# A change to a kernel

A Trainium2 kernel in raw Bass. Each change is traced through the code before it is run; then its result is given, and at the end why.

## The inputs

From the reference program:

~~~python
D_MODEL = 2048
BATCH = 1
SEQ = 256
DEPTH = 2
DIFF_HEADS = 8
DIFF_QK_DIM = 64
DIFF_V_DIM = 128
DIFF_WIDTH = DIFF_HEADS * DIFF_V_DIM
MLA_HEADS = 8
MLA_Q_RANK = 512
MLA_KV_RANK = 512
MLA_NOPE_DIM = 128
MLA_ROPE_DIM = 64
MLA_V_DIM = 128
MLA_WIDTH = MLA_HEADS * MLA_V_DIM
MIX_WIDTH = DIFF_WIDTH + MLA_WIDTH
IN_SIZES = (
    DIFF_HEADS * 2 * DIFF_QK_DIM,
    DIFF_HEADS * 2 * DIFF_QK_DIM,
    DIFF_WIDTH,
    DIFF_WIDTH,
    MLA_Q_RANK,
    MLA_KV_RANK,
    MLA_ROPE_DIM,
    MLA_WIDTH,
)
IN_WIDTH = sum(IN_SIZES)
ROPE_THETA = 10000.0
NUM_BUCKETS = 32
MAX_DISTANCE = 128
BLOCK_Q = 128
EPS = 1e-6
NEG_INF = -1e30
DEPTH_2 = 1
SSM_HEAD_DIM = 64
SSM_HEADS = D_MODEL // SSM_HEAD_DIM
D_SSM = SSM_HEADS * SSM_HEAD_DIM
SSM_GROUPS = 8
HEADS_PER_GROUP = SSM_HEADS // SSM_GROUPS
D_STATE = 128
CONV_WIDTH = 4
SSD_CHUNK = 128
D_XBC = D_SSM + 2 * SSM_GROUPS * D_STATE
ATT_HEAD_DIM = 128
ATT_HEADS = D_MODEL // ATT_HEAD_DIM
D_ATT = ATT_HEADS * ATT_HEAD_DIM
def setup_inputs(seed=0):
    out = dict(first_inputs(seed))
    for name, value in second_inputs(seed + 1).items():
        if name != "x":
            out[name + "_2"] = value
    return out
def setup_inputs(seed=0):
    import zlib
    import numpy as np
    out = dict(_drawn_inputs(seed))
    spreads = {}
    factors = {'diff_subln_g': 5.012, 'mla_q_norm_g': 8.0, 'mla_kv_norm_g': 8.0, 'conv_b_2': 5.491}
    for name, (base, spread) in spreads.items():
        noise = np.random.default_rng([zlib.crc32(name.encode()), seed]).standard_normal(out[name].shape)
        drawn = base * np.exp(spread * noise) if base else spread * noise
        out[name] = __import__('jax').numpy.asarray(drawn.astype(out[name].dtype))
    for name, factor in factors.items():
        out[name] = (out[name] * factor).astype(out[name].dtype)
    return out
~~~

## The kernel

This version passes the check below. Parts that the changes do not touch are left out, as marked.

~~~python
import itertools
import math
from contextlib import ExitStack
import concourse.bass as bass
from concourse import mybir
F32 = mybir.dt.float32
F32R = mybir.dt.float32r
ALU = mybir.AluOpType
ACT = mybir.ActivationFunctionType
P = 128
D = 2048
S = 256
T = S // P
DEPTH = 2
UNIT = 512
KC = 2
CHUNK = KC * UNIT
RING = 4
KT = D // P
# ... lines 20 to 23 left out
MH, NOPE, ROPE, MV = 8, 128, 64, 128
# ... lines 25 to 28 left out
SH, SG, HPG, SN = 32, 8, 4, 128
# ... lines 30 to 35 left out
C_G, C_QG, C_KVG, C_SUB, C_LAM, C_INIT = 0, 16, 20, 24, 152, 408
C_N = 410
B_PRE, B_MLP, B_SSM, B_CW, B_CB, B_DTB, B_AL, B_DS = 0, 16, 32, 48, 176, 208, 240, 272
B_N = 304
ROWS = ((0, P, P), (P, 3 * P, 0))
def unit_order():
# ... lines 42 to 59 left out
    yield ("up", 0), UC
    for g in range(1, GROUPS):
        yield ("up", g), UC
        yield from ((("down", g - 1, i), GT // KC) for i in range(4))
    yield from ((("down", GROUPS - 1, i), GT // KC) for i in range(4))
UNITS = {}
N_CHUNKS = 0
# ... lines 67 to 75 stand in the diff
    for key, n in sizes:
        out[key] = at
        at += n
# ... lines 79 to 93 left out
def build(nc, x, layer_c, w_in, w_uq, w_ukv, w_out, rel_table, block_c, rows_c, w_in_2,
          w_out_2, w_up, w_down, c_ident, c_tri, c_mask, c_bucket, c_rope, out):
    with ExitStack() as ctx:
        def sb(name, shape, dt=F32):
            return ctx.enter_context(nc.sbuf_tensor(name, shape, dt))
        def sem(name):
            return ctx.enter_context(nc.semaphore(name))
        pe, act, dve, pool, sp = nc.tensor, nc.scalar, nc.vector, nc.gpsimd, nc.sync
# ... lines 102 to 109 stand in the diff
        ident = sb("ident", [P, P])
        tri = sb("tri", [P, P])
        ones = sb("ones", [P, P])
        masks = sb("masks", [P, 2, S])
        minus_half = sb("minus_half", [P, 1])
        lc = sb("lc", [P, C_N])
        bc = sb("bc", [P, B_N])
        rope = sb("rope", [P, T, 2, ROPE])
        ARENA = 21 * 1024
        arena = sb("arena", [P, ARENA])
        stat = sb("stat", [P, 128])
        def cut(at, *shape):
            n = math.prod(shape)
            assert at + n <= ARENA, (at, n)
            ap = arena[:, at:at + n]
            if len(shape) == 2:
                return ap.rearrange("p (a b) -> p a b", b=shape[1])
            if len(shape) == 3:
                return ap.rearrange("p (a b c) -> p a b c", b=shape[1], c=shape[2])
# ... lines 129 to 136 stand in the diff
            sem(n) for n in ("ld_x", "ld_table", "ld_const", "ld_layer", "ld_bias"))
        ld_gain, vec_out, stored = sem("ld_gain"), sem("vec_out"), sem("stored")
        rounded, split, used = sem("rounded"), sem("split"), sem("used")
        evac_a, evac_v = sem("evac_a"), sem("evac_v")
        turned, turned_hi, turned_lo = sem("turned"), sem("turned_hi"), sem("turned_lo")
        squares, meaned, powered, diagonal = (
            sem("squares"), sem("meaned"), sem("powered"), sem("diagonal"))
        act_step, dve_step = sem("act_step"), sem("dve_step")
        consts_set, bias_made, bias_act, bias_dve = (
            sem("consts_set"), sem("bias_made"), sem("bias_act"), sem("bias_dve"))
        lam_in, lam_exp = sem("lam_in"), sem("lam_exp")
        scored, maxed, exped, weighed, p_turned, p_copied, applied = (
            sem(n) for n in ("scored", "maxed", "exped", "weighed", "p_turned", "p_copied", "applied"))
        o_squared, finished, out_turned, moved_hi, moved_lo = (
            sem(n) for n in ("o_squared", "finished", "out_turned", "moved_hi", "moved_lo"))
        gate_a, gate_ready = sem("gate_a"), sem("gate_ready")
        kr_turned, kr_back, roped, rope_turned, rope_act, rope_dve = (
            sem(n) for n in ("kr_turned", "kr_back", "roped", "rope_turned", "rope_act", "rope_dve"))
        dt_turned, dt_step, dt_exp, dt_ready, dt_summed, dt_sums_out = (
            sem(n) for n in ("dt_turned", "dt_step", "dt_exp", "dt_ready", "dt_summed", "dt_sums_out"))
        xs_turned, xs_copied, z_gate = sem("xs_turned"), sem("xs_copied"), sem("z_gate")
        cb_made, rows_made, decayed, scan_exp, masked, scan_x, scan_y, y_made = (
# ... lines 159 to 165 stand in the diff
        vec = cut(1024, DH, 512)
        bias = cut(19456, DH, S)
        diags = cut(18176, 4, P)
# ... lines 169 to 172 left out
        kr = cut(13 * 1024 + 256, T, ROPE)
        krd = cut(13 * 1024 + 512, T, 2 * ROPE)
        kr_f = cut(13 * 1024 + 768, S)
# ... lines 176 to 187 left out
        qkT2 = cut(4 * 1024, 32, S)
# ... lines 189 to 191 left out
        dt_f = cut(16896, S)
# ... lines 193 to 196 left out
        dA = cut(A + 4 * n2, T, SH)
        acs = cut(A + 5 * n2, 3, SH)
        aneg = cut(A + 7 * n2, SH)
        xbc = cut(4 * 1024, 32, S)
# ... lines 201 to 203 left out
        dec = cut(G + 1024, HPG, 3 * P)
        xdt = cut(G + 2560, T, HPG, HD)
        yb = cut(G + 3072, T, HPG * HD)
# ... lines 207 to 213 stand in the diff
        ss2 = stat[:, 8:10]
        r1, r_keep, r2 = stat[:, 40:42], stat[:, 42:44], stat[:, 44:46]
        def head_stats(e, maps):
# ... lines 217 to 223 left out
        size, landed_at, slot_sum = [CHUNK] * N_CHUNKS, [0] * N_CHUNKS, [0] * RING
        for key, (_, c0, n) in UNITS.items():
# ... lines 226 to 230 left out
        def sp_program():
# ... lines 232 to 234 left out
            def slot_free(c):
                if c >= RING:
                    sp.wait_ge(split, c - RING + 1)
            def load(c, src, n, k):
                slot_free(c)
                dst = raw[:, c % RING, 0:k * n].rearrange("p (k n) -> p k n", k=k)
                sp.dma_start(dst, src.rearrange("(k p) n -> p k n", p=P)).then_inc(landed[c % RING], 32)
            def unit(key, w, col):
                _, c0, n = UNITS[key]
                for j in range(n):
                    load(c0 + j, w[j * KC * P:(j + 1) * KC * P, col:col + UNIT], UNIT, KC)
            def low_rank(key, w, c_at, c_n, h0, hn):
                _, c0, n = UNITS[key]
                for j in range(n):
                    s = (c0 + j) % RING
                    slot_free(c0 + j)
                    for k in range(KC):
                        dst = raw[:, s, k * UNIT:(k + 1) * UNIT].rearrange("p (h c) -> p h c", h=hn)
                        r0 = (j * KC + k) * P
                        sp.dma_start(dst, w[r0:r0 + P, h0:h0 + hn, c_at:c_at + c_n]).then_inc(landed[s], 16)
            for l in range(DEPTH):
# ... lines 256 to 260 left out
                c0 = UNITS["kr", l][1]
# ... lines 262 to 294 left out
            def down(g):
                for i in range(4):
                    unit(("down", g, i), w_down[g * UNIT:(g + 1) * UNIT, :], i * UNIT)
            unit(("up", 0), w_up, 0)
            for g in range(1, GROUPS):
                unit(("up", g), w_up, g * UNIT)
                down(g - 1)
            down(GROUPS - 1)
# ... lines 303 to 315 stand in the diff
                    for kk in range(KC):
                        k = j * KC + kk
# ... lines 318 to 324 stand in the diff
                            pe.matmul(o, wh, al, start=False, stop=False, skip_group_check=True)
# ... lines 326 to 334 stand in the diff
                    for kk in range(KC):
                        k = j * KC + kk
                        wh, wl = w_hi[:, s, kk * UNIT:(kk + 1) * UNIT], w_lo[:, s, kk * UNIT:(kk + 1) * UNIT]
# ... lines 338 to 359 stand in the diff
                    ins.then_inc(used, 1)
            def turn(phase, kp, src, bank, before, scaled=True):
# ... lines 362 to 364 left out
                for kk in range(2):
                    for t in range(T):
                        k = 2 * kp + kk
                        o = pa[:, bank, kk * S + t * P:kk * S + (t + 1) * P]
# ... lines 369 to 409 left out
            for l in range(DEPTH):
# ... lines 411 to 426 left out
                pe.wait_ge(evac_a, OUT_A["kr", l])
                pe.wait_ge(evac_v, OUT_V["kr", l])
# ... lines 429 to 465 left out
                def latent_hook(j):
                    if j == 0:
                        pe.wait_ge(evac_v, OUT_V["kr", l])
# ... lines 469 to 503 left out
                pe.wait_ge(evac_a, OUT_A["vb", l, 1])
                pe.wait_ge(evac_v, OUT_V["vb", l, 1])
# ... lines 506 to 534 left out
                row_unit(("o_mla", l, 0), a_hi, a_lo, 8, o_mla_hook)
                for i in range(1, 4):
                    row_unit(("o_mla", l, i), a_hi, a_lo, 8)
# ... lines 538 to 542 left out
            have_turned("pre", 0)
            def pre_hook(j):
                if j + 3 < UC:
# ... lines 546 to 554 stand in the diff
            pe.wait_ge(evac_v, OUT_V["v2", 3])
            def dil_score(h):
                g = head_no("dil", 0, h)
                pe.wait_ge(maxed, g)
                q, k = qkT2[:, h, :], qkT2[:, AH + h, :]
                pe.matmul(pa[:, 0, 0:P], q[:, 0:P], k[:, 0:P], start=True, stop=True)
                pe.matmul(pa[:, 0, P:3 * P], q[:, P:S], k[:, 0:S], start=True, stop=True).then_inc(scored, 1)
            def dil_slot(slot):
                for h, (score_at, turn_at, apply_at) in enumerate(DIL_AT):
# ... lines 564 to 574 left out
            pe.wait_ge(evac_v, OUT_V["dt",])
# ... lines 576 to 580 left out
            def turn_x(i):
                b = i % 2
                pe.wait_ge(evac_a, OUT_A["conv", i // 2])
# ... lines 584 to 613 left out
            def scan_score(g):
                b_g, c_g = xbc[:, 16 + g, :], xbc[:, 24 + g, :]
                if g == 0:
                    pe.wait_ge(evac_a, OUT_A["conv", 7])
# ... lines 618 to 661 left out
            for i in range(1, 4):
                row_unit(("o_ssm", i), a_hi, a_lo)
# ... lines 664 to 667 left out
            def mlp_hook(j):
# ... lines 669 to 671 left out
                    have_turned("mlp", j + 1)
            def down(g):
                b = g % 2
# ... lines 675 to 683 stand in the diff
            n_step = 0
            def step(ins):
                nonlocal n_step
                n_step += 1
                ins.then_inc(act_step, 1)
                act.wait_ge(act_step, n_step)
            def no_hook(j):
                pass
            def round_chunk(c):
                if c >= N_CHUNKS:
                    return
                s = c % RING
                act.wait_ge(landed[s], landed_at[c])
                if c >= RING:
# ... lines 698 to 721 stand in the diff
                if gain is None:
                    act.copy(a_hi[:, a0 + 2 * kp:a0 + 2 * kp + 2, :],
                             pa[:, bank, :].rearrange("p (k s) -> p k s", k=2)).then_inc(turned_hi, 1)
                    return
                for kk in range(2):
                    k = 2 * kp + kk
                    ins = act.activation(a_hi[:, a0 + k, :], pa[:, bank, kk * S:(kk + 1) * S], ACT.Copy,
                                         scale=gain[:, k:k + 1])
                ins.then_inc(turned_hi, 1)
            def square(dst, src, total):
                return act.activation(dst, src, ACT.Square, accum_out=total)
            def exp_step(g, e, maps, scores):
                _, neg, den, _ = head_stats(e, maps)
# ... lines 735 to 741 left out
            def p_copy(g):
# ... lines 743 to 745 left out
                act.copy(pt_s, pa[:, 2, 0:3 * P]).then_inc(p_copied, 1)
            def move_hi(g, ot, dst):
                act.wait_ge(out_turned, g + 1)
                act.copy(dst, ot).then_inc(moved_hi, 1)
            diff_ot, mla_ot, tail_ot = pa[:, 3, S:2 * S], pa[:, 1, 0:S], pa[:, 2, 0:S]
            for dst, src in ((bucket[0:33, :], c_bucket), (table[0:32, :], rel_table)):
                act.dma_start(dst, src).then_inc(ld_table, 16)
            for dst, src in ((tri[:, :], c_tri), (masks[:, :, :], c_mask), (bc[:, :], block_c),
                             (rope[:, :, :, :], c_rope)):
                act.dma_start(dst, src).then_inc(ld_const, 16)
            for h in range(0, DH, 2):
                act.wait_ge(bias_made, h + 1)
                act.copy(vec[:, h, :], pa[:, h % 4, :]).then_inc(bias_act, 1)
# ... lines 759 to 765 left out
            for l in range(DEPTH):
# ... lines 767 to 782 left out
                act.wait_ge(evac_v, OUT_V["va_za", l, 3])
                act.wait_ge(evac_a, OUT_A["va_za", l, 3])
# ... lines 785 to 810 left out
                act.wait_ge(evac_a, OUT_A["c", l, 1])
# ... lines 812 to 818 left out
                def latent_hook(j):
                    if j == 0:
                        act.wait_ge(kr_turned, l + 1)
                        act.copy(kr, pa[:, 3, 0:T * ROPE].rearrange("p (t c) -> p t c", t=T)).then_inc(kr_back, 1)
# ... lines 823 to 829 left out
                def rope_out():
                    act.wait_ge(rope_turned, l + 1)
                    act.copy(qrT[:, 0:2, :], pa[:, 0, :].rearrange("p (a s) -> p a s", a=2))
                    act.copy(krT, pa[:, 2, 0:S]).then_inc(rope_act, 1)
# ... lines 834 to 838 left out
                act.wait_ge(evac_v, OUT_V["zb", l, 1])
                act.wait_ge(evac_a, OUT_A["zb", l, 1])
# ... lines 841 to 856 left out
                for i in range(4):
                    unit(("o_mla", l, i), none_out, lambda j: mla_slot(16 + j) if i == 0 else None, late=i == 3)
                    c = slice(i * UNIT, (i + 1) * UNIT)
                    act.wait_ge(evac_v, OUT_V["o_mla", l, i])
# ... lines 861 to 868 left out
            pre_col = bc[:, B_PRE:B_PRE + KT]
            for kp in range(3):
                turn_hi("pre", kp, kp % 2, pre_col)
            def pre_hook(j):
# ... lines 873 to 879 stand in the diff
                for h, (score_at, turn_at, apply_at) in enumerate(DIL_AT):
                    g = head_no("dil", 0, h)
# ... lines 882 to 887 left out
            unit(("dt",), none_out, late=True)
            act.wait_ge(dt_step, 3)
            act.activation(aneg, bc[:, B_AL:B_AL + SH], ACT.Exp)
            act.activation(v1, v1, ACT.Exp).then_inc(dt_exp, 1)
            act.wait_ge(evac_a, OUT_A["z2", 3])
            act.wait_ge(evac_v, OUT_V["z2", 3])
# ... lines 894 to 896 left out
            def conv_slot(slot):
                if slot % 2 == 0 and 2 <= slot <= 16:
                    i = (slot - 2) // 2
                    act.wait_ge(xs_turned, i + 1)
                    act.copy(xs[:, :, 2 * P * i:2 * P * (i + 1)],
                             pa[:, i % 2, :].rearrange("p (t c) -> p t c", t=T)).then_inc(xs_copied, 1)
                if slot >= 24:
# ... lines 904 to 910 stand in the diff
                unit(("conv", i), silu_out, lambda j: conv_slot(UC * (i - 4) + j) if i >= 4 else None)
            def scan_slot(slot):
                for g, (score_at, apply_at) in enumerate(SCAN_AT):
                    if slot == apply_at:
                        act.wait_ge(y_gated, g + 1)
                        for t in range(T):
                            ins = square(ysq, yb[:, t, :], stat[:, 28 + t:29 + t])
                            if t == 0:
                                step(ins)
# ... lines 920 to 932 left out
            for i in range(4):
                unit(("o_ssm", i), none_out, ssm_hook if i == 0 else no_hook, late=i == 3)
                c = slice(i * UNIT, (i + 1) * UNIT)
                act.wait_ge(evac_v, OUT_V["o_ssm", i])
# ... lines 937 to 943 left out
            mlp_col = bc[:, B_MLP:B_MLP + KT]
            for kp in range(4):
                turn_hi("mlp", kp, kp, mlp_col)
            def mlp_hook(j):
                if j + 4 < UC:
# ... lines 949 to 968 stand in the diff
                    unit(("down", g, i), none_out)
            up(0)
            for g in range(1, GROUPS):
                up(g)
                down(g - 1)
            down(GROUPS - 1)
            act.wait_ge(evac_v, OUT_V["down", GROUPS - 1, 3])
# ... lines 976 to 981 left out
        def dve_program():
            n_step = n_mean = 0
            def step(ins):
                nonlocal n_step
                n_step += 1
                ins.then_inc(dve_step, 1)
                dve.wait_ge(dve_step, n_step)
            def no_hook(j):
                pass
            def split_chunk(c):
                if c >= N_CHUNKS:
                    return
                s = c % RING
                dve.wait_ge(rounded, c + 1)
# ... lines 996 to 1023 stand in the diff
                if gain is None:
                    hi = a_hi[:, a0 + 2 * kp:a0 + 2 * kp + 2, :]
                    dve.tensor_tensor(a_lo[:, a0 + 2 * kp:a0 + 2 * kp + 2, :],
                                      pa[:, bank, :].rearrange("p (k s) -> p k s", k=2), hi.bitcast(F32),
                                      ALU.subtract).then_inc(turned_lo, 1)
                    return
                for kk in range(2):
                    k = 2 * kp + kk
                    ins = dve.scalar_tensor_tensor(a_lo[:, a0 + k, :], pa[:, bank, kk * S:(kk + 1) * S],
                                                   gain[:, k:k + 1], a_hi[:, a0 + k, :].bitcast(F32),
                                                   ALU.mult, ALU.subtract)
                ins.then_inc(turned_lo, 1)
            def power(ss, width):
                nonlocal n_mean
                n_mean += 1
                dve.tensor_scalar(ss, ss, 1.0 / width, EPS, ALU.mult, ALU.add).then_inc(meaned, 1)
# ... lines 1040 to 1050 left out
            def max_step(g, e, maps, scores, mask, scale, busy):
                mx, neg, _, _ = head_stats(e, maps)
# ... lines 1053 to 1062 left out
            def reciprocal_step(g, e, maps):
                _, _, den, rec = head_stats(e, maps)
                dve.wait_ge(exped, g + 1)
                step(dve.reciprocal(rec, den))
            def move_lo(g, ot, lo, hi):
                dve.wait_ge(moved_hi, g + 1)
                dve.tensor_tensor(lo, ot, hi.bitcast(F32), ALU.subtract).then_inc(moved_lo, 1)
# ... lines 1070 to 1083 left out
            for l in range(DEPTH):
                dve.wait_ge(ld_layer, 16 * (l + 1))
                for i in range(2):
                    at = C_LAM + 128 * i
# ... lines 1088 to 1091 left out
                step(dve.tensor_tensor(stat[:, 62:63], stat[:, 61:62], stat[:, 60:61], ALU.subtract))
                dve.tensor_tensor(stat[:, 62:63], stat[:, 62:63], lc[:, C_INIT:C_INIT + 1], ALU.subtract)
                g_col = lc[:, C_G:C_G + KT]
# ... lines 1095 to 1099 left out
                for i in range(4):
                    unit(("qk", l, i), cols_out(qkT[:, 4 * i + 2:4 * i + 4, :]), qk_hook if i == 0 else no_hook)
                if l == 0:
                    dve.wait_ge(ld_bias, 16)
# ... lines 1104 to 1111 stand in the diff
                    za = tok[:, t, 1024:2048].rearrange("p (h v) -> p h v", h=DH)
                    gain = lc[:, C_SUB:C_SUB + DV].unsqueeze(1).to_broadcast([P, DH, DV])
                    ins = dve.scalar_tensor_tensor(za, za, lc[:, C_INIT + 1:C_INIT + 2], gain, ALU.mult, ALU.mult)
                step(ins)
                def diff_slot(slot):
                    for h, (score_at, turn_at, apply_at, move_at) in enumerate(DIFF_AT):
                        g = head_no("diff", l, h)
                        if slot == score_at:
                            max_step(g, 0, 2, sc[0], bias[:, h, :], DQK ** -0.5, g - 1)
                            reciprocal_step(g, 0, 2)
                            *_, rec = head_stats(0, 2)
# ... lines 1123 to 1150 left out
                dve.wait_ge(evac_v, OUT_V["c", l, 1])
# ... lines 1152 to 1171 left out
                dve.wait_ge(evac_a, OUT_A["uq_rope", l])
                dve.wait_ge(evac_v, OUT_V["uq_rope", l])
# ... lines 1174 to 1225 left out
                for i in range(4):
                    unit(("o_mla", l, i), add_out(xres, i), lambda j: mla_slot(16 + j) if i == 0 else None,
                         late=i == 3)
                    if l == DEPTH - 1:
# ... lines 1230 to 1232 left out
                        dve.wait_ge(evac_v, OUT_V["o_mla", l, i])
# ... lines 1234 to 1243 left out
            for _ in range(2):
                step(dve.tensor_tensor(ss2, ss2, r_keep, ALU.mult))
            power(ss2, D)
            step(dve.tensor_tensor(r1, r_keep, r2, ALU.mult))
            make_diags(2)
            pre_col = bc[:, B_PRE:B_PRE + KT]
            for kp in range(3):
                turn_lo("pre", kp, kp % 2, pre_col)
            def pre_hook(j):
                if j + 3 < UC:
                    turn_lo("pre", j + 3, (j + 3) % 2, pre_col)
                if j == UC - 1:
# ... lines 1256 to 1262 stand in the diff
                for h, (score_at, turn_at, apply_at) in enumerate(DIL_AT):
                    g = head_no("dil", 0, h)
                    if slot == score_at:
                        max_step(g, h % 2, 1, sc2[h % 2], masks[:, 1, :], AD ** -0.5, g - 2 if h else g - 1)
                        reciprocal_step(g, h % 2, 1)
                    if slot == apply_at:
                        dve.wait_ge(applied, g + 1)
                        *_, rec = head_stats(h % 2, 1)
                        o = pa[:, 3, 0:2 * P].rearrange("p (t v) -> p t v", t=2)
                        for t in range(T):
                            ins = dve.tensor_scalar(v2t[:, t, h * AD:(h + 1) * AD], o[:, t, :], rec[:, t:t + 1], None,
                                                    ALU.mult)
# ... lines 1275 to 1282 stand in the diff
                n_dt += 1
                ins.then_inc(dt_step, 1)
                dve.wait_ge(dt_step, n_dt)
            unit(("dt",), dt_out, late=True)
            dve.wait_ge(dt_turned, 1)
            step(dve.tensor_copy(dt, pa[:, 3, 0:T * SH].rearrange("p (t c) -> p t c", t=T)))
            dt_chain(dve.tensor_tensor(dt, dt, bc[:, B_DTB:B_DTB + SH].unsqueeze(1).to_broadcast([P, T, SH]),
                                       ALU.add))
# ... lines 1291 to 1293 left out
            dt_chain(dve.tensor_scalar(v2, v1, 2.0, None, ALU.add))
# ... lines 1295 to 1304 left out
            dve.scalar_tensor_tensor(dA, dt, -1.0, aneg.unsqueeze(1).to_broadcast([P, T, SH]), ALU.mult,
                                     ALU.mult).then_inc(dt_ready, 1)
            def dt_sums():
                dve.wait_ge(dt_summed, 1)
                dve.tensor_copy(acs[:, 0, :], pa[:, 3, 0:SH])
                step(dve.tensor_copy(acs[:, 2, :], pa[:, 3, SH:2 * SH]))
                dve.tensor_tensor(acs[:, 1, :], acs[:, 0, :], pa[:, 3, 2 * SH:3 * SH],
                                  ALU.subtract).then_inc(dt_sums_out, 1)
            def conv_slot(slot):
                if slot == 19:
                    dt_sums()
# ... lines 1316 to 1326 stand in the diff
                        step(ins)
                        for f in range(4):
# ... lines 1329 to 1335 stand in the diff
            def scan_slot(slot):
                for g, (score_at, apply_at) in enumerate(SCAN_AT):
                    if slot == apply_at:
                        dve.wait_ge(scan_y, g + 1)
                        dve.tensor_tensor(yb, yb, pa[:, 3, :].rearrange("p (t c) -> p t c", t=T),
                                          ALU.add).then_inc(y_made, 1)
# ... lines 1342 to 1351 left out
                    if slot == score_at:
# ... lines 1353 to 1359 left out
                        for r in range(HPG):
                            h = g * HPG + r
                            for blk, t in ((0, 0), (1, 1), (2, 1)):
                                at = (r % 2) * S + t * P
# ... lines 1364 to 1379 left out
            for i in range(4):
# ... lines 1381 to 1384 left out
                dve.wait_ge(evac_v, OUT_V["o_ssm", i])
# ... lines 1386 to 1392 left out
            for n in range(2 * T):
                t, c = n // 2, slice(n % 2 * (D // 2), (n % 2 + 1) * (D // 2))
                dve.scalar_tensor_tensor(xres[:, t, c], tmp[:, t, c], stat[:, 42 + t:43 + t], xres[:, t, c],
                                         ALU.mult, ALU.add).then_inc(x_half, 1)
# ... lines 1397 to 1400 left out
            mlp_col = bc[:, B_MLP:B_MLP + KT]
            for kp in range(4):
                turn_lo("mlp", kp, kp, mlp_col)
            def mlp_hook(j):
                if j + 4 < UC:
                    turn_lo("mlp", j + 4, (j + 4) % 4, mlp_col)
                if j == UC - 2:
# ... lines 1408 to 1419 stand in the diff
            def down(g):
                for i in range(4):
                    unit(("down", g, i), add_out(mix, i))
            up(0)
            for g in range(1, GROUPS):
                up(g)
                down(g - 1)
            down(GROUPS - 1)
            dve.wait_ge(evac_v, OUT_V["down", GROUPS - 1, 3])
# ... lines 1429 to 1434 left out
            for t in range(T):
                dve.scalar_tensor_tensor(xres[:, t, :], tmp[:, t, :], stat[:, 2 + t:3 + t], xres[:, t, :],
                                         ALU.mult, ALU.add).then_inc(x_out, 1)
        def pool_program():
            n_mean = 0
            def power(dst, src):
# ... lines 1441 to 1444 left out
                pool.tensor_tensor(dst, src, minus_half[:, 0:1].to_broadcast([P, n]), ALU.pow).then_inc(powered, 1)
            def load_layer(l):
                pool.dma_start(lc[:, :], layer_c[l * P:(l + 1) * P, :]).then_inc(ld_layer, 16)
            def load_gain(i, dst):
                pool.dma_start(dst, rows_c[i * P:(i + 1) * P, :]).then_inc(ld_gain, 16)
# ... lines 1450 to 1563 left out
~~~

## The check

Each version is built for the chip and then run in the instruction-level simulator with its race detector on. The run must end, and the outputs must be finite and agree with the reference within bounds. A version can fail by a data race, a semaphore race, a deadlock, NaN or inf, wrong values, a read of memory that it has not written, or a refusal by the build. The simulator fills memory that was never written with NaN and refuses most reads of bytes that still belong to an earlier tile.

## Change 1, to the kernel above

~~~diff
--- before.py
+++ after.py
@@ -67,9 +67,22 @@
 for _key, _n in unit_order():
     UNITS[_key] = (len(UNITS), N_CHUNKS, _n)
     N_CHUNKS += _n
+BANKS, BEFORE = {}, {}
+_holder = {}
+for _u, _key in enumerate(UNITS):
+    if _key[0] == "up" or (_key[0] == "qk2" and _key[1] % 2 == 1):
+        BANKS[_key] = (4, 5, 6, 7)
+    elif _key[0] == "qk2":
+        BANKS[_key] = (0, 1, 2, 3)
+    elif _key[0] == "down":
+        BANKS[_key] = (0, 1) if _key[2] % 2 == 0 else (2, 3)
+    else:
+        BANKS[_key] = (0, 1) if _u % 2 == 0 else (2, 3)
+    BEFORE[_key] = max((_holder[b] for b in BANKS[_key] if b in _holder), default=None)
+    _holder.update({b: _u for b in BANKS[_key]})
 ACT_KEEPS_OUT = ("kr", "dt", "o_diff", "o_mla", "o_ssm", "down")
 OUT_A = dict(zip(UNITS, itertools.accumulate(key[0] not in ACT_KEEPS_OUT for key in UNITS)))
-OUT_V = dict(zip(UNITS, itertools.accumulate(key[0] != "up" for key in UNITS)))
+OUT_V = dict(zip(UNITS, itertools.accumulate(1 for key in UNITS)))
 KEYS = list(UNITS)
 def offsets(*sizes):
     at, out = 0, {}
@@ -102,8 +115,8 @@
         raw = sb("raw", [P, RING, CHUNK])
         w_hi = sb("w_hi", [P, RING, CHUNK], F32R)
         w_lo = sb("w_lo", [P, RING, CHUNK], F32R)
-        a_hi = sb("a_hi", [P, KT, S], F32R)
-        a_lo = sb("a_lo", [P, KT, S], F32R)
+        a = sb("a", [P, KT, 2, S], F32R)
+        a_hi, a_lo = a[:, :, 0, :], a[:, :, 1, :]
         b_hi = sb("b_hi", [P, 8, S], F32R)
         b_lo = sb("b_lo", [P, 8, S], F32R)
         xres = sb("xres", [P, T, D])
@@ -129,8 +142,10 @@
             return ap
         def flat(ap):
             return ap.rearrange("p a s -> p (a s)")
-        pg = ctx.enter_context(nc.psum_tensor("pg", [P, 2, 2, 512], F32))
-        pa = ctx.enter_context(nc.psum_tensor("pa", [P, 4, 512], F32))
+        ps = ctx.enter_context(nc.psum_tensor("ps", [P, 8, 512], F32))
+        pa = ps[:, 4:8, :]
+        def bank(key, i):
+            return ps[:, BANKS[key][i], :]
         bias_dram = nc.dram_tensor("bias_scratch", (P, DH, 512), F32, kind="Internal").ap()
         landed = [sem(f"landed{s}") for s in range(RING)]
         ld_x, ld_table, ld_const, ld_layer, ld_bias = (
@@ -159,7 +174,7 @@
             sem(n) for n in ("cb_made", "rows_made", "decayed", "scan_exp", "masked", "scan_x",
                              "scan_y", "y_made"))
         y_gated, y_squared, scan_out = sem("y_gated"), sem("y_squared"), sem("scan_out")
-        hidden_r, hidden = sem("hidden_r"), sem("hidden")
+        hidden_sq, hidden_r, hidden = sem("hidden_sq"), sem("hidden_r"), sem("hidden")
         gained, x_half, gain_free, x_out = sem("gained"), sem("x_half"), sem("gain_free"), sem("x_out")
         bucket = cut(0, 512)
         table = cut(512, DH)
@@ -207,7 +222,7 @@
         ysq = cut(G + 3584, HPG * HD)
         mix = cut(4 * 1024, T, D)
         tmp3 = cut(12 * 1024, T, D)
-        h_t = cut(0, 2, 2, UNIT)
+        h_t = arena[:, 0:4 * UNIT].rearrange("p (b f s) -> p b f s", b=2, f=4)
         parts = stat[:, 0:4 * T].rearrange("p (t i) -> p t i", t=T)
         gained_parts = stat[:, 16:16 + 4 * T].rearrange("p (t i) -> p t i", t=T)
         two = stat[:, 12:16].rearrange("p (t i) -> p t i", t=T)
@@ -303,13 +318,13 @@
         def pe_program():
             def no_hook(j):
                 pass
-            def begin(u):
-                if u >= 2:
-                    pe.wait_ge(evac_a, OUT_A[KEYS[u - 2]])
-                    pe.wait_ge(evac_v, OUT_V[KEYS[u - 2]])
+            def begin(key):
+                if BEFORE[key] is not None:
+                    pe.wait_ge(evac_a, OUT_A[KEYS[BEFORE[key]]])
+                    pe.wait_ge(evac_v, OUT_V[KEYS[BEFORE[key]]])
             def col_unit(key, a0=0, hook=no_hook):
-                u, c0, chunks = UNITS[key]
-                begin(u)
+                _, c0, chunks = UNITS[key]
+                begin(key)
                 for j in range(chunks):
                     s = (c0 + j) % RING
                     pe.wait_ge(split, c0 + j + 1)
@@ -318,7 +333,7 @@
                         for f in range(4):
                             wh = w_hi[:, s, kk * UNIT + f * P:kk * UNIT + (f + 1) * P]
                             wl = w_lo[:, s, kk * UNIT + f * P:kk * UNIT + (f + 1) * P]
-                            o = pg[:, u % 2, f // 2, (f % 2) * S:(f % 2 + 1) * S]
+                            o = bank(key, f // 2)[:, (f % 2) * S:(f % 2 + 1) * S]
                             ah, al = a_hi[:, a0 + k, :], a_lo[:, a0 + k, :]
                             first, final = k == 0 and f % 2 == 0, k == chunks * KC - 1
                             pe.matmul(o, wh, ah, start=first, stop=False, skip_group_check=True)
@@ -326,9 +341,26 @@
                             ins = pe.matmul(o, wl, ah, start=False, stop=final, skip_group_check=True)
                     ins.then_inc(used, 1)
                     hook(j)
+            def wide_unit(key, hook=no_hook):
+                _, c0, chunks = UNITS[key]
+                begin(key)
+                for j in range(chunks):
+                    s = (c0 + j) % RING
+                    pe.wait_ge(split, c0 + j + 1)
+                    for kk in range(KC):
+                        k = j * KC + kk
+                        for f in range(4):
+                            wh = w_hi[:, s, kk * UNIT + f * P:kk * UNIT + (f + 1) * P]
+                            wl = w_lo[:, s, kk * UNIT + f * P:kk * UNIT + (f + 1) * P]
+                            pe.matmul(bank(key, f), wh, a[:, k, :, :].rearrange("p i s -> p (i s)"),
+                                      start=k == 0, stop=False, skip_group_check=True)
+                            ins = pe.matmul(bank(key, f)[:, 0:S], wl, a_hi[:, k, :], start=False,
+                                            stop=k == chunks * KC - 1, skip_group_check=True)
+                    ins.then_inc(used, 1)
+                    hook(j)
             def row_unit(key, hi, lo, a0=0, hook=no_hook):
-                u, c0, chunks = UNITS[key]
-                begin(u)
+                _, c0, chunks = UNITS[key]
+                begin(key)
                 for j in range(chunks):
                     s = (c0 + j) % RING
                     pe.wait_ge(split, c0 + j + 1)
@@ -338,22 +370,22 @@
                         for t in range(T):
                             ah = hi[:, a0 + k, t * P:(t + 1) * P]
                             al = lo[:, a0 + k, t * P:(t + 1) * P]
-                            o = pg[:, u % 2, t, :]
+                            o = bank(key, t)
                             pe.matmul(o, ah, wh, start=k == 0, stop=False)
                             pe.matmul(o, ah, wl, start=False, stop=False)
                             ins = pe.matmul(o, al, wh, start=False, stop=k == chunks * KC - 1)
                     ins.then_inc(used, 1)
                     hook(j)
             def narrow_unit(key, n, kc):
-                u, c0, chunks = UNITS[key]
-                begin(u)
+                _, c0, chunks = UNITS[key]
+                begin(key)
                 for j in range(chunks):
                     s = (c0 + j) % RING
                     pe.wait_ge(split, c0 + j + 1)
                     for kk in range(kc):
                         k = j * kc + kk
                         wh, wl = w_hi[:, s, kk * n:(kk + 1) * n], w_lo[:, s, kk * n:(kk + 1) * n]
-                        o = pg[0:n, u % 2, 0, 0:S]
+                        o = bank(key, 0)[0:n, 0:S]
                         pe.matmul(o, wh, a_hi[:, k, :], start=k == 0, stop=False)
                         pe.matmul(o, wh, a_lo[:, k, :], start=False, stop=False)
                         ins = pe.matmul(o, wl, a_hi[:, k, :], start=False, stop=k == chunks * kc - 1)
@@ -546,9 +578,9 @@
                     turn("pre", j + 3, y_tiles, (j + 3) % 2, 2)
                 if j + 1 < UC:
                     have_turned("pre", j + 1)
-            col_unit(("qk2", 0), 0, pre_hook)
+            wide_unit(("qk2", 0), pre_hook)
             for i in range(1, 8):
-                col_unit(("qk2", i))
+                wide_unit(("qk2", i))
             for i in range(4):
                 row_unit(("v2", i), a_hi, a_lo)
             pe.wait_ge(evac_a, OUT_A["v2", 3])
@@ -675,9 +707,9 @@
                 pe.wait_ge(hidden, g + 1)
                 for i in range(4):
                     row_unit(("down", g, i), b_hi[:, 4 * b:4 * b + 4, :], b_lo[:, 4 * b:4 * b + 4, :])
-            col_unit(("up", 0), 0, mlp_hook)
+            wide_unit(("up", 0), mlp_hook)
             for g in range(1, GROUPS):
-                col_unit(("up", g))
+                wide_unit(("up", g))
                 down(g - 1)
             down(GROUPS - 1)
         def act_program():
@@ -698,24 +730,29 @@
                     act.wait_ge(used, c - RING + 1)
                 act.copy(w_hi[:, s, 0:size[c]], raw[:, s, 0:size[c]]).then_inc(rounded, 1)
             def unit(key, evac, hook=no_hook, late=False):
-                u, c0, chunks = UNITS[key]
+                _, c0, chunks = UNITS[key]
                 for j in range(chunks):
                     if not (late and j == chunks - 1):
                         round_chunk(c0 + j + RING)
                     hook(j)
                 act.wait_ge(used, c0 + chunks)
-                evac(u % 2)
+                evac(key)
                 if late:
                     round_chunk(c0 + chunks - 1 + RING)
             def rows_out(dst):
-                def evac(par):
-                    act.copy(dst, pg[:, par, 0, :]).then_inc(evac_a, 1)
+                def evac(key):
+                    act.copy(dst, bank(key, 0)).then_inc(evac_a, 1)
                 return evac
             def cols_out(dst):
-                def evac(par):
-                    act.copy(dst, pg[:, par, 0, :].rearrange("p (f s) -> p f s", f=2)).then_inc(evac_a, 1)
+                def evac(key):
+                    act.copy(dst, bank(key, 0).rearrange("p (f s) -> p f s", f=2)).then_inc(evac_a, 1)
                 return evac
-            def none_out(par):
+            def lows_out(dst):
+                def evac(key):
+                    b = BANKS[key][0]
+                    act.copy(dst, ps[:, b:b + 4, S:2 * S]).then_inc(evac_a, 1)
+                return evac
+            def none_out(key):
                 pass
             def turn_hi(phase, kp, bank, gain=None, a0=0):
                 act.wait_ge(turned, TURN[phase] + kp + 1)
@@ -873,7 +910,7 @@
                 if j + 3 < UC:
                     turn_hi("pre", j + 3, (j + 3) % 2, pre_col)
             for i in range(8):
-                unit(("qk2", i), cols_out(qkT2[:, 4 * i:4 * i + 2, :]), pre_hook if i == 0 else no_hook)
+                unit(("qk2", i), lows_out(qkT2[:, 4 * i:4 * i + 4, :]), pre_hook if i == 0 else no_hook)
             for i in range(4):
                 unit(("v2", i), rows_out(v2t[:, 0, i * UNIT:(i + 1) * UNIT]))
             def dil_slot(slot):
@@ -904,7 +941,7 @@
                     act.wait_ge(used, UNITS["conv", 7][1] + slot - 24 + 1)
                     turn_hi("att", slot - 24, 2 + slot % 2)
             for i in range(8):
-                def silu_out(par):
+                def silu_out(key):
                     act.wait_ge(evac_v, OUT_V["conv", i])
                     t4 = xbc[:, 4 * i:4 * i + 4, :]
                     act.activation(t4, t4, ACT.Silu).then_inc(evac_a, 1)
@@ -949,20 +986,14 @@
                     turn_hi("mlp", j + 4, (j + 4) % 4, mlp_col)
             def up(g):
                 b = g % 2
-                def evac(par):
+                def evac(key):
+                    if g >= 2:
+                        act.wait_ge(hidden, g - 1)
+                    lows_out(h_t[:, b, :, :])(key)
                     for i in range(2):
-                        r = h_t[:, b, i, :]
-                        if g >= 2:
-                            act.wait_ge(hidden, g - 1)
-                        ins = act.activation(r, pg[:, par, i, :], ACT.Relu)
-                        if i == 0:
-                            step(ins)
-                        else:
-                            ins.then_inc(evac_a, 1)
-                            act.wait_ge(evac_a, OUT_A["up", g])
-                        step(act.activation(r, r, ACT.Square))
+                        act.wait_ge(hidden_sq, 2 * g + i + 1)
                         act.copy(b_hi[:, 4 * b + 2 * i:4 * b + 2 * i + 2, :],
-                                 r.rearrange("p (f s) -> p f s", f=2)).then_inc(hidden_r, 1)
+                                 h_t[:, b, 2 * i:2 * i + 2, :]).then_inc(hidden_r, 1)
                 unit(("up", g), evac, mlp_hook if g == 0 else no_hook)
             def down(g):
                 for i in range(4):
@@ -996,28 +1027,31 @@
                 dve.tensor_tensor(w_lo[:, s, 0:size[c]], raw[:, s, 0:size[c]],
                                   w_hi[:, s, 0:size[c]].bitcast(F32), ALU.subtract).then_inc(split, 1)
             def unit(key, evac, hook=no_hook, late=False):
-                u, c0, chunks = UNITS[key]
+                _, c0, chunks = UNITS[key]
                 for j in range(chunks):
                     if not (late and j == chunks - 1):
                         split_chunk(c0 + j + RING)
                     hook(j)
                 dve.wait_ge(used, c0 + chunks)
-                evac(u % 2)
+                evac(key)
                 if late:
                     split_chunk(c0 + chunks - 1 + RING)
             def rows_out(dst):
-                def evac(par):
-                    dve.tensor_copy(dst, pg[:, par, 1, :]).then_inc(evac_v, 1)
+                def evac(key):
+                    dve.tensor_copy(dst, bank(key, 1)).then_inc(evac_v, 1)
                 return evac
             def cols_out(dst):
-                def evac(par):
-                    dve.tensor_copy(dst, pg[:, par, 1, :].rearrange("p (f s) -> p f s", f=2)).then_inc(evac_v, 1)
+                def evac(key):
+                    dve.tensor_copy(dst, bank(key, 1).rearrange("p (f s) -> p f s", f=2)).then_inc(evac_v, 1)
                 return evac
+            def highs_in(dst, key, f, n):
+                b = BANKS[key][f]
+                return dve.tensor_tensor(dst, dst, ps[:, b:b + n, 0:S], ALU.add)
             def add_out(dst, i):
-                def evac(par):
+                def evac(key):
                     d = [dst[:, t, i * UNIT:(i + 1) * UNIT] for t in range(T)]
-                    dve.tensor_tensor(d[0], d[0], pg[:, par, 0, :], ALU.add)
-                    dve.tensor_tensor(d[1], d[1], pg[:, par, 1, :], ALU.add).then_inc(evac_v, 1)
+                    dve.tensor_tensor(d[0], d[0], bank(key, 0), ALU.add)
+                    dve.tensor_tensor(d[1], d[1], bank(key, 1), ALU.add).then_inc(evac_v, 1)
                 return evac
             def turn_lo(phase, kp, bank, gain=None, a0=0):
                 dve.wait_ge(turned_hi, TURN[phase] + kp + 1)
@@ -1104,8 +1138,8 @@
                     dve.wait_ge(ld_const, 64)
                 for i in range(4):
                     unit(("va_za", l, i), rows_out(tok[:, 1, i * UNIT:(i + 1) * UNIT]))
-                def kr_out(par):
-                    dve.tensor_copy(kr_f[0:ROPE, :], pg[0:ROPE, par, 0, 0:S]).then_inc(evac_v, 1)
+                def kr_out(key):
+                    dve.tensor_copy(kr_f[0:ROPE, :], bank(key, 0)[0:ROPE, 0:S]).then_inc(evac_v, 1)
                 unit(("kr", l), kr_out, late=True)
                 dve.wait_ge(gate_a, 2 * l + 1)
                 for t in range(T):
@@ -1256,7 +1290,10 @@
                     for t in range(T):
                         dve.tensor_scalar(xres[:, t, :], tmp[:, t, :], r_keep[:, t:t + 1], None, ALU.mult)
             for i in range(8):
-                unit(("qk2", i), cols_out(qkT2[:, 4 * i + 2:4 * i + 4, :]), pre_hook if i == 0 else no_hook)
+                def wide_out(key):
+                    dve.wait_ge(evac_a, OUT_A[key])
+                    highs_in(qkT2[:, 4 * i:4 * i + 4, :], key, 0, 4).then_inc(evac_v, 1)
+                unit(("qk2", i), wide_out, pre_hook if i == 0 else no_hook)
             for i in range(4):
                 unit(("v2", i), rows_out(v2t[:, 1, i * UNIT:(i + 1) * UNIT]))
             def dil_slot(slot):
@@ -1275,8 +1312,8 @@
                         ins.then_inc(finished, 1)
             for i in range(4):
                 unit(("z2", i), rows_out(z[:, 1, i * UNIT:(i + 1) * UNIT]), lambda j: dil_slot(UC * i + j))
-            def dt_out(par):
-                dve.tensor_copy(dt_f[0:SH, :], pg[0:SH, par, 0, 0:S]).then_inc(evac_v, 1)
+            def dt_out(key):
+                dve.tensor_copy(dt_f[0:SH, :], bank(key, 0)[0:SH, 0:S]).then_inc(evac_v, 1)
             n_dt = 0
             def dt_chain(ins):
                 nonlocal n_dt
@@ -1316,11 +1353,11 @@
                 if slot >= 24:
                     turn_lo("att", slot - 24, 2 + slot % 2)
             for i in range(8):
-                def taps_out(par):
-                    ps = [pg[:, par, f // 2, (f % 2) * S:(f % 2 + 1) * S] for f in range(4)]
+                def taps_out(key):
+                    sums = [bank(key, f // 2)[:, (f % 2) * S:(f % 2 + 1) * S] for f in range(4)]
                     for f in range(4):
                         at = 4 * i + f
-                        ins = dve.tensor_scalar(flat(xbc[:, at:at + 1, :]), ps[f],
+                        ins = dve.tensor_scalar(flat(xbc[:, at:at + 1, :]), sums[f],
                                                 bc[:, B_CW + 4 * at + 3:B_CW + 4 * at + 4],
                                                 bc[:, B_CB + at:B_CB + at + 1], ALU.mult, ALU.add)
                     for j in (1, 2, 3):
@@ -1329,7 +1366,7 @@
                             at = 4 * i + f
                             dst = flat(xbc[:, at:at + 1, j:S])
                             tap = B_CW + 4 * at + 3 - j
-                            ins = dve.scalar_tensor_tensor(dst, ps[f][:, 0:S - j], bc[:, tap:tap + 1], dst,
+                            ins = dve.scalar_tensor_tensor(dst, sums[f][:, 0:S - j], bc[:, tap:tap + 1], dst,
                                                            ALU.mult, ALU.add)
                     ins.then_inc(evac_v, 1)
                 unit(("conv", i), taps_out, lambda j: conv_slot(UC * (i - 4) + j) if i >= 4 else None)
@@ -1408,12 +1445,18 @@
                     step(dve.memset(mix, 0.0))
             def up(g):
                 b = g % 2
-                def evac(par):
+                def evac(key):
+                    r = [h_t[:, b, 2 * i:2 * i + 2, :] for i in range(2)]
+                    dve.wait_ge(evac_a, OUT_A[key])
+                    highs_in(r[0], key, 0, 2)
+                    highs_in(r[1], key, 2, 2).then_inc(evac_v, 1)
+                    dve.wait_ge(evac_v, OUT_V[key])
+                    for i in range(2):
+                        dve.scalar_tensor_tensor(r[i], r[i], 0.0, r[i], ALU.max, ALU.mult).then_inc(hidden_sq, 1)
                     for i in range(2):
                         dve.wait_ge(hidden_r, 2 * g + i + 1)
-                        r3 = h_t[:, b, i, :].rearrange("p (f s) -> p f s", f=2)
                         hi = b_hi[:, 4 * b + 2 * i:4 * b + 2 * i + 2, :]
-                        ins = dve.tensor_tensor(b_lo[:, 4 * b + 2 * i:4 * b + 2 * i + 2, :], r3, hi.bitcast(F32),
+                        ins = dve.tensor_tensor(b_lo[:, 4 * b + 2 * i:4 * b + 2 * i + 2, :], r[i], hi.bitcast(F32),
                                                 ALU.subtract)
                     ins.then_inc(hidden, 1)
                 unit(("up", g), evac, mlp_hook if g == 0 else no_hook)
~~~

### Trace

1. The hunks in diff order.
- The unit table gains `BANKS` and `BEFORE`, and `OUT_V` now counts every unit.
- `a_hi` and `a_lo` become strided views of one `a` [P, KT, 2, S].
- `pg` and `pa` become one `ps` of 8 banks, with `pa = ps[:, 4:8, :]`.
- `hidden_sq` is a new semaphore, and `h_t` is reshaped to [P, 2, 4, 256].
- PE: `begin(key)` waits by `BEFORE`. `wide_unit` is new. Row, column and narrow units use `bank(key, i)`. The `qk2` and `up` units become wide.
- ACT: evacuations take a key, `lows_out` copies columns S:2S of four banks, and `up` no longer does Relu and Square.
- DVE: `highs_in` adds columns 0:S. `wide_out` and the new `up` evac are added. Taps, `kr` and `dt` only change how they name their bank.

2. Space and shapes. `a` takes 16·2·256·4 = 32 KiB, the sum of the two old tensors. `ps` takes 8·2 KiB = 16 KiB, all of PSUM and equal to `pg` plus `pa`. `h_t` takes 2·4·256 = 2048 elements, as before. There is no growth.

3. Is `wide_unit` arithmetically right? For each k and f, `wh` times `a[:, k, :, :]` flattened streams 512 contiguous columns, [hi | lo], into one bank. That is exactly the 512-column limit. Then `wl` times `a_hi` adds to columns 0:S. `start=k == 0` clears the bits of the whole bank once per f, and the following `wl` matmul finds the bits set and adds. Columns 0:S hold hi·hi + lo·hi and columns S:2S hold hi·lo, so their sum is the old three products. The last write to S:2S has `stop=False`, but the Trainium skill's page on PSUM says `last_mm` has no observable effect. The arithmetic holds when the bank belongs to the unit alone.

4. Does the `qk2` evacuation order hold? ACT copies S:2S of four banks to `qkT2` and increments `evac_a`. DVE waits `evac_a >= OUT_A[key]`, then `highs_in` reads one PSUM operand and one SBUF operand, which is legal, and increments `evac_v`. The ACT and DVE accesses of the banks are ordered by that wait. `OUT_A` counts `qk2` once and so does `OUT_V`.

5. Which banks do the `qk2` units use beside the transposes? `qk2` 0 has (0, 1, 2, 3). Its hook calls `turn("pre", j + 3, y_tiles, (j + 3) % 2, 2)`, into `pa` banks 0 and 1, which are `ps` 4 and 5. These are disjoint. `qk2` 1 has 4..7, and the holder map has no earlier unit there, so `BEFORE` is None. `have_turned("pre", j + 1)` runs up to j = 6, that is kp = 7, so the last pair has been requested as turned before `qk2` 1 begins. The helper's body is left out, but its role is to hold matmuls until `a_hi` and `a_lo` of that pair are written, which also means `pa` has been read. `qk2` 3 waits on `qk2` 1 and `qk2` 2 on `qk2` 0. The last units on the pools are `qk2` 6 and 7.

6. After `qk2` the `v2` units take pairs from 0..3, and `BEFORE` gives the latest holder of either bank. Before `dil_score` writes `pa[:, 0, ...]`, PE waits on `OUT_A["v2", 3]` and `OUT_V["v2", 3]`. These counts are cumulative, so `qk2` 7's banks 4..7 are evacuated. That closes the return of `pa`. `z2`, `dt`, `conv` and `o_ssm` stay in 0..3, so scan work in `pa` does not meet them.

7. Now `up`. `BANKS[("up", g)] = (4, 5, 6, 7)` for every g, including g = 0. Who else uses 4..7 while `up` 0 runs? ACT runs `for kp in range(4): turn_hi("mlp", kp, kp, mlp_col)`, then in `mlp_hook` calls `turn_hi("mlp", j + 4, (j + 4) % 4, mlp_col)`. DVE does the same with `turn_lo`. `turn` writes `o = pa[:, bank, kk * S + t * P:...]`, and `turn_hi`/`turn_lo` read `pa[:, bank, ...]`. So the transposes of the `mlp` phase use `pa` banks 0..3, which are `ps` 4..7, the very banks that `up` 0 accumulates in. Unlike `qk2` 0, this phase overlaps.

8. Do waits separate them? `begin(("up", 0))` has `BEFORE` = `("qk2", 7)`, evacuated long ago, so that wait passes and says nothing of the transposes. UC is 8 (16 k tiles, KC = 2), so the hook has real work for j = 0..3, kp = 4..7.
- Chunk j = 0: PE waits on `split` only, then its f = 0 matmul writes `ps` 4 with start, f = 1 writes 5, f = 2 writes 6 and f = 3 writes 7. ACT and DVE may still be reading kp = 1, 2 and 3 from `ps` 5, 6 and 7. The lines just before the unit are left out. The hook's `have_turned("mlp", j + 1)` shows that pairs are awaited one by one, which would make kp = 1 awaited only after chunk 0.
- Hook 0: the printed consumers require a turn of kp = 4 in `pa` bank 0 = `ps` 4. PE's transpose lands on the partial sums of f = 0.
- Chunk j = 1: PE writes `ps` 4 again for f = 0. The hook awaited kp = 1, not kp = 4, so ACT's `turn_hi("mlp", 4, 0)` and DVE's `turn_lo` read `ps` 4 while PE writes it. Nothing printed orders the pair.

9. Could unseen lines save this? A wait for all four pairs before `up` 0 would leave hook 0 and chunk 1 in conflict. Even full ordering would not keep the values: kp = 4's transpose overwrites the sums of f = 0 in both halves, and the matmul of chunk 1 could in turn overwrite or add to the transposed tile before it is read. The Trainium skill's PSUM page says any two engines in one bank and quadrant at once collide, and colliding reads mostly return wrong data.

10. Remaining places. In `up` evac, ACT waits `hidden >= g - 1` before reusing `h_t` slot b, and DVE waits `evac_a`, adds, increments `evac_v`, then waits on `OUT_V[key]` before the in-place max-times product. That gives relu(r)·r = relu squared. `hidden_sq` counts 2 per group, matching `2 * g + i + 1`. ACT rounds, `hidden_r` follows, and DVE forms `b_lo`. There is no cycle, since ACT's waits are on DVE work issued earlier in the chain. `up` g for g >= 1 waits on `up` g − 1 through `BEFORE`. `down` uses pairs in 0..3, and each `down` unit waits on the last holder of its pair through `BEFORE`.

11. Weighing. The build has no evident objection, and the earlier phases hold. The first fault met is at `up` 0: its accumulators share `ps` 4..7 with the `mlp` transposes. PE writes and ACT/DVE reads of the same banks are unordered on every schedule, ahead of the wrong sums that would follow. The forecast is a data race in PSUM, with wrong values as the lesser alternative.

Verdict before the run: it fails with a data race (chance of passing: 4 in 100).

### Result

The version failed with a data race.

~~~text
PsumBankConflict: PSUM bank conflict (core 0): PE WRITE(ps) and the earlier Activation READ(ps) both use PSUM bank 5, partitions 0-31, and nothing orders them: the earlier instruction is Activation instruction #1051 and engine PE is only synchronized with Activation instructions through #1049.
Prior Instruction I-19079 : ACT Activation out=[dt.float32r@a_set+1536:[[8192, 128], [1, 256]]] in=[dt.float32@ps_set+2816:[[4096, 128], [1, 256]], 0, dt.float32@bc_set+19:[[304, 128], [1, 1]], 0] func=ActivationFunctionType.Copy  update:S[turned_hi]++1
Current Instruction I-12455 :  PE Matmult out=[dt.float32@ps_set+2560:[[4096, 128], [1, 512]]] in=[dt.float32r@a_set:[[8192, 128], [1, 512]], dt.float32r@w_hi_set+1152:[[4096, 128], [1, 128]]] start_tensor_calc=True stop_tensor_calc=False tile_size=(128, 128) tile_position=(0, 0) 
~~~

## Trying a fix

Step 8 found this. PE's output `ps_set+2560` is bank 5 for f = 1, k = 0 of `up` 0; Activation's input `ps_set+2816` with `bc_set+19` is `turn_hi` for k = 3, so kp = 1. `BEFORE` knows only unit holders. `up` 0 needs banks apart from `pa`, like `qk2` 0.

~~~diff
--- before.py
+++ after.py
@@ -71,7 +71,7 @@
 _holder = {}
 for _u, _key in enumerate(UNITS):
-    if _key[0] == "up" or (_key[0] == "qk2" and _key[1] % 2 == 1):
+    if (_key[0] == "up" and _key[1] > 0) or (_key[0] == "qk2" and _key[1] % 2 == 1):
         BANKS[_key] = (4, 5, 6, 7)
-    elif _key[0] == "qk2":
+    elif _key[0] in ("qk2", "up"):
         BANKS[_key] = (0, 1, 2, 3)
     elif _key[0] == "down":
~~~

`up` 0 takes banks 0 to 3 after `o_ssm` 3 is evacuated, leaving 4 to 7 to the `mlp` transposes. `up` 1 enters 4 to 7 after the hook has awaited kp = 7. The first two units of `down(0)` wait for `up` 0 through `BEFORE`. Counts and space stay as they were. The risks are the left-out `have_turned` body and the new `hidden_sq` chain, which this run has not exercised; its waits form no cycle. Chance of passing: 90 in 100.

The patched version passed the check.

The run confirms that `up` 0 in banks 0 to 3 no longer meets the "mlp" transposes, and that the later wide units agree with the reference, in simulation; the patched version was not run on a chip. The patch cures the fault. It gives up only the placing of `up` 0 in 4 to 7: the unit stays wide, and `down(0)` already waits for `hidden`. That the hook awaits kp = 7 rests partly on a left-out guard.

## Why change 1 failed

The rule is that of the Trainium skill's page on PSUM: accesses of one bank and quadrant by two different engines must be ordered, reads included. `begin` waits on `("qk2", 7)`, which says nothing of the transposes.

Before the change, `pg` and `pa` were separate tensors, so accumulators never met transposes. On a chip the page gives a `PSUM_COLLISION` or wrong reads. Even without overlap in time, a kp = 4 transpose would overwrite partial sums (not run).

The trace in hindsight. The forecast was right, and by the right cause. Steps 7 and 8 decided it, and both hold; step 8 had already named kp = 1 among the reads still open at chunk 0. What stands before `up` 0 rested on left-out lines; the message settles it, since PE had not awaited that read. The second harm in steps 8 and 9, a kp = 4 transpose landing on the sums of f = 0, was not reached by the failing run, and the patched version does not have it. Its pass also supports steps 3, 4 and 10 on the wide units' arithmetic and hand-offs, in simulation.

To carry over. When separate PSUM tensors are merged and an accumulator's banks are chosen by a table, list for each unit what its hooks write and read in those banks while it runs. A wait on the last accumulating unit in a bank does not cover transposes that use the same bank outside the table after that unit's evacuation.
